# A change to a kernel

A Trainium2 kernel in raw Bass. Each change is traced through the code before it is run; then its result is given, and at the end why.

## The inputs

From the reference program:

~~~python
D_MODEL = 1024
BATCH = 1
SEQ = 512
DEPTH = 1
CHUNK = 64
MIX_WIDTH = D_MODEL
CONV_W = MIX_WIDTH // 2
LRU_W = MIX_WIDTH - CONV_W
N_CONV_HEADS = 8
N_LRU_HEADS = 8
CONV_HD = CONV_W // N_CONV_HEADS
LRU_HD = LRU_W // N_LRU_HEADS
SHORT_CONV_K = 3
LRU_CONV_K = 4
LRU_C = 8.0
N_IN = 3 * CONV_W + 2 * LRU_W
PEER_HEADS = 8
PEER_TOPK = 16
N_KEYS = 128
N_EXPERTS = N_KEYS * N_KEYS
PEER_DK = 128
PEER_DK_HALF = PEER_DK // 2
PEER_BLOCK = 128
EPS = 1e-6
MIX_WIDTH_2 = D_MODEL
MOBA_WIDTH = MIX_WIDTH_2 // 2
MOBA_HEAD_DIM = 64
MOBA_HEADS = MOBA_WIDTH // MOBA_HEAD_DIM
MOBA_BLOCK = 256
MOBA_TOPK = 3
QUERY_CHUNK = 128
GDN_WIDTH = MIX_WIDTH_2 - MOBA_WIDTH
GDN_HEAD_DIM = 128
GDN_HEADS = GDN_WIDTH // GDN_HEAD_DIM
GDN_CONV = 4
GDN_CHUNK = 64
IN_SPLITS = (MOBA_WIDTH,) * 4 + (GDN_WIDTH,) * 4 + (GDN_HEADS, GDN_HEADS)
IN_WIDTH = sum(IN_SPLITS)
RMS_EPS = 1e-6
NEG_INF = -1e30
_drawn_inputs = setup_inputs
def setup_inputs(seed=0):
    out = dict(first_inputs(seed))
    for name, value in second_inputs(seed + 1).items():
        if name != "x":
            out[name + "_2"] = value
    return out
def setup_inputs(seed=0):
    import zlib
    import numpy as np
    out = dict(_drawn_inputs(seed))
    spreads = {}
    factors = {'norm1_g': 3.989, 'b_r': 8.0, 'b_i': 8.0, 'gn_a': 7.615, 'gn_b': 7.588, 'norm2_g': 5.241}
    for name, (base, spread) in spreads.items():
        noise = np.random.default_rng([zlib.crc32(name.encode()), seed]).standard_normal(out[name].shape)
        drawn = base * np.exp(spread * noise) if base else spread * noise
        out[name] = __import__('jax').numpy.asarray(drawn.astype(out[name].dtype))
    for name, factor in factors.items():
        out[name] = (out[name] * factor).astype(out[name].dtype)
    return out
~~~

## The kernel

This version passes the check below. Parts that the changes do not touch are left out, as marked.

~~~python
from contextlib import ExitStack
import concourse.bass as bass
from concourse import mybir
P = 128
D = 1024
KC = D // P
T = 512
TB = T // P
F32 = mybir.dt.float32
F32R = mybir.dt.float32r
U32 = mybir.dt.uint32
ALU = mybir.AluOpType
# ... lines 13 to 20 left out
SPLIT = 2
# ... lines 22 to 33 left out
TOK_PER_UNIT = 8
TD = 384
GT = TD // P
TB_ORDER = (3, 0, 1, 2)
SLOTS = 128
BANDS = ((0, 2, 16, 0), (2, 2, 8, 32), (4, 4, 4, 48), (8, 8, 2, 64))
SUMS = 80
RING_U = 8
RING = 11
COLS = {}
_n = 0
for _name, _k in (("n1", 8), ("n2", 8), ("fin", 8), ("pre2", 8), ("post2", 8), ("gn", 8),
                  ("cbb", 4), ("br", 4), ("bi", 4), ("lam", 4), ("gdn", 1),
                  ("caw", 12), ("cbw", 16), ("c2w", 48), ("bada", 48), ("c", 8), ("alog", 4), ("dtb", 4)):
    COLS[_name] = _n
    _n += _k
N_COLS = _n
GH = 4
LEVELS = 7
MH = 8
def second_block_steps():
    steps = []
    slots = iter(range(MH * TB + 4))
    def attend():
# ... lines 58 to 68 stand in the diff
    for w in range(28):
        if 12 <= w < 20:
            steps.append(("square", w - 12))
        steps.append(("unit", w))
        if 1 <= w <= 12:
            steps.append(("tanh", w - 1))
        if w <= 12:
            steps.append(("conv", w))
        if 12 <= w < 20:
            steps.append(("sum", w - 12))
        if w == 13:
            steps.append(("rates", 0))
        if w == 14:
            steps.append(("rates_turned", 0))
        if w == 16:
            steps.append(("cumulate", 0))
        if 13 <= w <= 20:
            steps.append(("scale", w - 13))
        if w >= 20 and w % 2 == 0:
            steps.append(("rows", w // 2 - 10))
        if w >= 20 and w % 2 == 1:
            steps.append(("products", w // 2 - 10))
            steps.append(("decay", w // 2 - 10))
    steps.append(("unit", 28))
    fill = 29
    steps += [("mask", 0, 0), ("mask", 0, 1)]
    for level in range(LEVELS):
        for what, tb in (("M", 0), ("M", 1), ("X", 0), ("M", 2), ("X", 1), ("M", 3), ("X", 2), ("X", 3)):
            if (what, level) == ("X", 0):
                steps.append((what, level, tb))
            if what == "X":
                if fill < 32:
                    steps.append(("unit", fill))
                elif fill == 32:
                    steps += [("values", q) for q in range(TB)]
                    attend()
                elif not (level == 6 and tb % 2):
                    attend()
                fill += 1
            if (what, level) != ("X", 0):
                steps.append((what, level, tb))
            if (what, level, tb) in (("X", 5, 1), ("X", 6, 1)):
                steps.append(("tokens", level - 5))
            if what == "M" and 4 * level + tb + 2 < 4 * LEVELS:
                steps.append(("mask", level + (tb + 2) // 4, (tb + 2) % 4))
    for kind, n in (("solve", 0), ("tokens", 2), ("solve", 1), ("read", 0), ("scan", 0), ("tokens", 3), ("solve", 2),
                    ("read", 1), ("scan", 1), ("solve", 3), ("read", 2), ("scan", 2), ("read", 3), ("scan", 3)):
        steps.append((kind, n))
        if kind == "scan":
            steps.append(("gsquare", n))
            if n >= 2:
                steps.append(("groot", n - 2))
# ... lines 121 to 127 stand in the diff
    for c in range(KC):
        steps.append(("unit", 32 + c))
    steps.append(("msum", 0))
    return steps
STEPS2 = second_block_steps()
JOBS, READERS = {}, []
def _jobs():
    def job(name, readers=1):
        JOBS[name] = len(READERS)
        READERS.append(readers)
    for st in STEPS2:
        kind, n = st[0], st[1:]
        if kind == "rates":
            job(("ba",))
        if kind == "rates_turned":
            job(("bat",))
        if kind == "cumulate":
            job(("cum",))
        if kind == "products":
            job(("gcr", *n), 2)
            job(("br", *n))
            job(("kk", *n))
            job(("qk", *n))
        if kind == "M":
# ... lines 152 to 164 left out
        if kind == "scan":
            job(("o", *n))
            if n[0] < TB - 1:
# ... lines 168 to 186 left out
def build(nc, A, out):
    with ExitStack() as ctx:
# ... lines 189 to 192 left out
        PS = ctx.enter_context(nc.psum_tensor("PS", [P, 8, 512], F32))
# ... lines 194 to 247 left out
        tmp = region("tmp", 26648, 2, 512)
# ... lines 249 to 257 left out
        S = region("S", 0, TB * HEADS * 2, N_KEYS)
# ... lines 259 to 261 left out
        vt = region("vt", 0, TB, D)
# ... lines 263 to 278 left out
        bestv = region("bestv", 23312, TB * HEADS, TOPK)
        bestp = region("bestp", 19584, HEADS, TOPK, dt=U32)
        pickf = region("pickf", 19968, 2, 128)
        zs = region("zs", 23824, 2, TB * HEADS)
        routed_sb = [region(f"routed{i}", 20240 + 384 * i, 3, 128) for i in range(TB)]
# ... lines 284 to 293 left out
        AT = region("AT", 6144, TB, 512)
        IT = region("IT", 8192, TB, 512)
        Dm = region("Dm", 10240, TB, 512)
        DTm = region("DTm", 12288, TB, 512)
# ... lines 298 to 302 left out
        avt = raw[:, 2:4, :].rearrange("p a (b c) -> p (a b) c", b=2)
        aq = region("aq", 18432, 4, T)
        ak = region("ak", 20480, 4, T)
# ... lines 306 to 310 left out
        az = region("az", 24600, 4, T)
# ... lines 312 to 314 left out
        PT = [region("PT0", 24064, 1, 512)[:, 0, :], region("PT1", 30616, 1, 512)[:, 0, :]]
# ... lines 316 to 320 left out
        mx = region("mx", 0, KC, T)
# ... lines 322 to 365 left out
        tmp_ready = sem("tmp_ready")
        ahi_ready = sem("ahi_ready")
        alo_ready = sem("alo_ready")
# ... lines 369 to 429 left out
        s_full = sem("s_full")
# ... lines 431 to 437 left out
        p_dve = sem("p_dve")
# ... lines 439 to 457 left out
        tok_act = sem("tok_act")
        wu_ready = sem("wu_ready")
        vn_ready = sem("vn_ready")
        o_ready = sem("o_ready")
        state_ready = sem("state_ready")
        avt_ready = sem("avt_ready")
        z_th = sem("z_th")
        l_ready = sem("l_ready")
        nm_ready = sem("nm_ready")
        e_ready = sem("e_ready")
        p_ready = sem("p_ready")
        pt_ready = sem("pt_ready")
        om_ready = sem("om_ready")
        pv_done = sem("pv_done")
        kd_chain = sem("kd_chain")
        mx_ready = sem("mx_ready")
        out_ready = sem("out_ready")
        def bank(*name):
            return 2 + JOBS[name] % 4
        def wait_full(eng, *name):
            n = JOBS[name]
            eng.wait_ge(bank_full[n % 4], n // 4 + 1)
        def wait_free(eng, *name):
            n = JOBS[name]
# ... lines 482 to 488 stand in the diff
            return n + 1 if n < 8 else n - 7 if n < 24 else n - 15
        def freed_by(name):
            n = JOBS[name]
            return sum(READERS[n % 4:n + 1:4])
        def full(ins, *name):
            ins.then_inc(bank_full[JOBS[name] % 4], 1)
        def freed(ins, *name):
            ins.then_inc(bank_free[JOBS[name] % 4], 1)
        block = ctx.enter_context(nc.Block())
        NQ = N_KEYS // QUAD
        SCORED_AFTER = {2: 0, 4: 1, 6: 2}
        ADA_AFTER = {3: 4, 5: 5, U_OUT + 1: 6, U_OUT + 2: 7, U_OUT + 3: 8, U_OUT + 4: 9, U_Q + 2: 10, U_Q + 4: 11}
        Y_ORDER = (0, 1, 4, 5, 6, 2, 7, 3)
        Y_SQUARE = (11, 14, 15, 16, 17, 18, 19, 20)
        Y_SUM = (12, 15, 16, 17, 18, 19, 20, 20)
        Y_SCALE = (13, 16, 17, 18, 19, 20, 20, 20)
        GATE_BANKS = ((3, 4), (6, 7))
# ... lines 506 to 511 stand in the diff
        GATES_IN = [[g for g in range(TD // GROUP) if (N2 - N1 - 1) * g // (TD // GROUP) == k - 1] for k in range(N2 - N1)]
        FIRST_ROW = 10
        DOTS_A, DOTS_B = 72, 51
        POINTS = 3 * 18
        DOTS_IN_ROUTING = [4 + (POINTS - 4) * d // DOTS_A for d in range(DOTS_A)]
        DOTS_IN_U = [(TD // GROUP) * d // DOTS_B for d in range(DOTS_B)]
        SUMS_FROM, SUMS_TO = 3, 126
        SUMS_IN_V = [SUMS_FROM + (SUMS_TO - SUMS_FROM) * d // SLOTS for d in range(SLOTS)]
        def buffer(s):
            if s < DOTS_A:
                return (0, 1, 2, 3, 11, 12)[s % 6]
            return (s - DOTS_A) % RING_U if s < SLOTS else (s - SLOTS + RING_U) % RING
        def fetches(s):
            return sum(1 for n in range(s + 1) if buffer(n) == buffer(s))
        def reader_before(s):
            return max((n for n in range(s) if buffer(n) == buffer(s)), default=None)
        def consumed(s):
            if s < DOTS_A:
                return FIRST_ROW + 4 + (N1 - FIRST_ROW - 4) * s // DOTS_A
            if s < DOTS_A + DOTS_B:
                return N1 + 1 + (N2 - N1 - 1) * (s - DOTS_A) // DOTS_B
            if s < SLOTS:
                return N2 + (s - DOTS_A - DOTS_B) // 2
# ... lines 535 to 561 left out
        def _(sp_):
# ... lines 563 to 642 left out
            for w in range(8):
                if w == 2:
                    sp_.wait_ge(pv_done, MH * TB)
                    sp_.wait_ge(wu_ready, TB)
# ... lines 647 to 652 left out
        def _(pool):
# ... lines 654 to 711 left out
            def fetch(s):
# ... lines 713 to 718 left out
                elif DOTS_A <= s < SLOTS:
                    pool.wait_ge(routed_ready, GT)
                elif s >= SLOTS:
# ... lines 722 to 727 left out
            for n in range(2 * N_KEYS):
                if n < N_KEYS or n % 4 != 3:
                    lower(U_EU + n, n)
                while fetched < 2 * SLOTS and fetched_at(fetched) <= n:
# ... lines 732 to 741 left out
            for st in STEPS2:
                kind, n, tb = st[0], st[1], st[-1]
# ... lines 744 to 751 left out
                if kind == "mask":
                    if n == 0 and tb == 0:
                        pool.wait_ge(at_ready, TB)
                        pool.wait_ge(pool_made, 4)
                    if n or tb >= 2:
# ... lines 757 to 759 left out
                        else:
                            pool.wait_ge(d_ready, TB + before[1] + 1)
# ... lines 762 to 764 left out
        def _(pe):
            def linear(u, k, bank, r=None, split=None, order=range(KC), between=None, n_tok=T):
# ... lines 767 to 770 left out
                for i, c in enumerate(order):
                    if split is not None:
                        pe.wait_ge(alo_ready, split + i + 1)
                    for n, (w, x) in enumerate(((w_hi, act_hi), (w_lo, act_hi), (w_hi, act_lo))):
                        mm = pe.matmul(PS[:, bank, 0:n_tok], w[:, k % SPLIT, c * P:(c + 1) * P], x[:, c, 0:n_tok],
# ... lines 776 to 778 left out
                mm.then_inc(unit_done, 1)
# ... lines 780 to 782 left out
            def square_sum(first, c, count, index, mat):
# ... lines 784 to 786 left out
                mm = pe.matmul(PS[:, 6 + index % 2, :], mat[:, :], sq[:, (first + c) % 2, :],
                               start=(c == 0), stop=(c == count - 1))
                mm.then_inc(sq_used, 1)
# ... lines 790 to 792 left out
            def ada_half(h):
                pe.wait_ge(ada_acc, h + 1)
                for n in range(4):
                    mm = pe.matmul(PS[:, 5, 4 * h + n:4 * h + n + 1], acc[:, h % 2, n * P:(n + 1) * P], ones[:, 0:1],
                                   start=True, stop=True)
                mm.then_inc(ada_done, 1)
# ... lines 799 to 802 left out
            for u in range(U_OUT):
# ... lines 804 to 806 left out
                elif u >= 11:
# ... lines 808 to 849 left out
            def scores(n):
# ... lines 851 to 857 left out
                for e in range(2):
                    mm = pe.matmul(PS[:, 3 + n % 2, 256 * e:256 * e + 256], qT[:, 2 * hp + e, tb * P:(tb + 1) * P],
                                   keys[:, 2 * hp + e, :], start=True, stop=True)
                mm.then_inc(score_ps, 1)
# ... lines 862 to 872 left out
            for n in range(len(SCORED_AFTER), TB * 4):
                scores(n)
            pe.wait_ge(hsum_ready, 1)
            for c in range(KC):
                mm = pe.transpose(PS[:, 6 + c // 4, (c % 4) * P:(c % 4 + 1) * P], hsum[:, c, :], ident[:, :])
            mm.then_inc(htok_ps, 1)
# ... lines 879 to 888 left out
            def gate_group(g):
# ... lines 890 to 892 left out
                for t in range(GROUP):
                    n = (GROUP * g + t) % ONEHOT
                    mm = pe.matmul(PS[:, 2 + g % 3, t * P:(t + 1) * P], hot[:, n, 0, :], hot[:, n, 1, :],
                                   start=True, stop=True)
                mm.then_inc(gate_ps, 1)
            for k in range(N2 - N1):
# ... lines 899 to 901 left out
                if k == 0:
                    for tb in range(GT):
# ... lines 904 to 906 left out
                        for n in range(3):
                            mm = pe.transpose(PS[:, 2, n * P:(n + 1) * P], routed_sb[tb][:, n, :], ident[:, :])
                        mm.then_inc(route_ps, 1)
# ... lines 910 to 916 left out
            def experts(b, k, r=None, start=False, stop=False):
# ... lines 918 to 924 left out
                for q in range(GT):
                    for half in range(2):
                        own = slice(512 * half, 512 * half + 512)
                        for n, (x, w) in enumerate(((act_hi, w_hi), (act_hi, w_lo), (act_lo, w_hi))):
                            mm = pe.matmul(PS[:, 2 * q + half, :], coef(x, k)[:, q, :], w[:, k % SPLIT, own],
                                           start=(start and n == 0), stop=(stop and n == 2), skip_group_check=True)
                mm.then_inc(unit_done, 1)
# ... lines 932 to 940 left out
            for i, c in enumerate(X_ORDER):
                pe.wait_ge(vt_act, 4 if i >= 3 else 3)
                pe.wait_ge(vt_dve, 4 if i >= 4 else 2 if i else 1)
                for q in range(TB):
                    mm = pe.transpose(PS[:, X_BANK[c], q * P:(q + 1) * P], vt[:, q, c * P:(c + 1) * P], ident[:, :])
                mm.then_inc(tail_done, 1)
            pe.wait_ge(pool_made, 4)
            def heads(name, lhs, rhs, at=None):
                b = bank(*name)
                wait_free(pe, *name)
                for h in range(GH):
                    mm = pe.matmul(PS[:, b, h * P:(h + 1) * P], lhs(h), rhs(h), start=True, stop=True)
                full(mm, *name)
            def both_sums(i, c):
                if i == 0:
                    pe.wait_ge(fg_ready, 1)
                pe.wait_ge(sq_ready, 24 + i + 1)
                mm = pe.matmul(PS[:, 7, :], fin2[:, c, :], sq[:, i % 2, :], start=(i == 0), stop=(i == KC - 1))
                mm.then_inc(sq_used, 1)
                if i == KC - 1:
                    pe.wait_ge(sq_added, KC - 1)
                    pe.matmul(PS[:, 6, :], ones[:, :], xsq, start=True, stop=True).then_inc(sq_added, 1)
                    pe.wait_ge(sq_used, 24 + KC)
                    pe.wait_ge(sq_added, KC)
                    pe.nop().then_inc(sum_ready, 2)
            def turned(name, src, n=4):
                b = bank(*name)
                wait_free(pe, *name)
                for h in range(n):
                    mm = pe.transpose(PS[:, b, h * P:(h + 1) * P], src(h), ident[:, :])
                full(mm, *name)
            for st in STEPS2:
                kind, n, tb = st[0], st[1], st[-1]
                t = slice(tb * P, (tb + 1) * P)
                if kind == "unit":
                    if n == 0:
                        pe.wait_ge(x_ready, 11)
                    if n == 1:
# ... lines 979 to 986 stand in the diff
                           between=both_sums if n == 0 else None)
                if kind == "rates":
                    pe.wait_ge(ba_lo_r, 1)
                    pe.wait_ge(p_dve, 12)
                    wait_free(pe, "ba")
                    for c in range(KC):
                        for i, (w, x) in enumerate(((ba_hi, act_hi), (ba_lo, act_hi), (ba_hi, act_lo))):
                            mm = pe.matmul(PS[0:8, bank("ba"), :], w[:, c, :], x[:, c, :],
                                           start=(c == 0 and i == 0), stop=(c == KC - 1 and i == 2))
                    full(mm, "ba")
                if kind == "rates_turned":
                    pe.wait_ge(ba_row, 1)
                    wait_free(pe, "bat")
                    for q in range(TB):
                        mm = pe.transpose(PS[:, bank("bat"), 8 * q:8 * q + 8], th2[0:8, 0, q * P:(q + 1) * P], ident[0:8, 0:8])
                    full(mm, "bat")
                if kind == "sum":
                    squares(32 + n, 1, 12 + n, ones)
                if kind == "cumulate":
                    pe.wait_ge(rate_ready, 1)
                    wait_free(pe, "cum")
                    pe.matmul(PS[:, bank("cum"), 0:16], upper[:, :], rate, start=True, stop=True)
                    full(pe.matmul(PS[:, bank("cum"), 16:32], ones[:, :], rate, start=True, stop=True), "cum")
# ... lines 1010 to 1039 left out
                if kind == "scan":
                    if tb:
                        pe.wait_ge(vn_ready, tb)
                    else:
                        pe.wait_ge(wu_ready, 1)
                        pe.wait_ge(at_ready, TB)
                    vn = M1[:, tb % 2, :] if tb else AT[:, 0, :]
                    wait_free(pe, "o", tb)
                    for h in range(GH):
                        o = PS[:, bank("o", tb), h * P:(h + 1) * P]
                        if tb:
                            pe.matmul(o, cv[:, h, t], h4(state)[:, h, :], start=True, stop=False)
                        mm = pe.matmul(o, h4(IT[:, tb, :])[:, h, :], h4(vn)[:, h, :], start=(tb == 0), stop=True)
                    full(mm, "o", tb)
                    if tb < TB - 1:
                        pe.wait_ge(tok_act, tb + 1)
                        heads(("su", tb), lambda h: cv[:, 4 + h, t], lambda h: h4(vn)[:, h, :])
                if kind == "values":
                    pe.wait_ge(p_dve, 24)
                    turned(("av", tb), lambda m: av[:, m, t])
                if kind == "gturn":
                    for h in range(GH):
                        wait_free(pe, "gt", h)
                        for q in range(TB):
# ... lines 1064 to 1099 stand in the diff
        @block.scalar
        def _(act):
            chain = Chain(act, act_chain)
            def upper_part(u, k, r=None):
                at = (lambda v: v) if r is None else (lambda v: r + v)
                if r is None:
                    act.wait_ge(raw_in[k % RAW], 16 * (u // RAW + 1))
                else:
                    act.wait_ge(raw_in[k % RAW], r * (16 // RAW) + 16 * (u // RAW + 1))
                if r is not None or u >= SPLIT:
                    act.wait_ge(unit_done, at(u - SPLIT + 1))
                act.activation(w_hi[:, k % SPLIT, :], raw[:, k % RAW, :], ACT.Copy).then_inc(hi_split, 1)
            def square(n, src):
                if n >= 2:
                    act.wait_ge(sq_used, n - 1)
                act.activation(sq[:, n % 2, :], src, ACT.Square).then_inc(sq_ready, 1)
            def root(index, width):
                act.wait_ge(sum_ready, index + 1)
                if index >= 2:
                    act.wait_ge(rinv_ready, index - 1)
                act.activation(rms[:, index % 2, :], PS[:, 6 + index % 2, :], ACT.Sqrt, bias=eps,
                               scale=1.0 / width).then_inc(rms_ready, 1)
            def operand(n, shift=None, chunk=None):
                act.wait_ge(tmp_ready, made(n))
                if shift is None:
                    act.activation(act_hi[:, n % 8 if chunk is None else chunk, :], tmp[:, n % 2, :], ACT.Copy).then_inc(ahi_ready, 1)
                else:
                    act.activation(act_hi[:, n % 8 if chunk is None else chunk, :], tmp[:, n % 2, :], ACT.Identity, bias=shift).then_inc(ahi_ready, 1)
# ... lines 1128 to 1139 left out
            act.activation(ba_hi[:, :, :].rearrange("p c n -> p (c n)"), ba_w[:, :], ACT.Copy).then_inc(ba_hi_r, 1)
            act.wait_ge(lam_neg, 1)
            act.activation(sp[1], sp[0], ACT.Exp, scale=-1.0).then_inc(lam_exp, 1)
            for u in range(U_OUT):
# ... lines 1144 to 1146 left out
                if kind == "xr":
                    act.activation(xrp[:, m, 3:515], PS[:, u % 3, :], ACT.Copy).then_inc(z_act, 1)
                if kind == "gr":
                    act.activation(gg[:, m, :], PS[:, u % 3, :], ACT.Gelu).then_inc(z_act, 1)
                if kind == "xa":
                    if m >= 2:
                        act.wait_ge(z_dve, 2 * (m - 2) + 1)
                    act.activation(xa[:, m % 2, :], PS[:, u % 3, :], ACT.Copy).then_inc(z_act, 1)
# ... lines 1155 to 1178 left out
            def y_upper(i):
                act.wait_ge(y_scaled, i + 1)
                act.activation(act_hi[:, Y_ORDER[i], :], y[:, Y_ORDER[i], :], ACT.Copy).then_inc(ahi_ready, 1)
# ... lines 1182 to 1198 left out
            def score_copy(n):
                act.wait_ge(score_ps, n + 1)
                act.activation(S[:, 4 * n:4 * n + 4, :].rearrange("p a b -> p (a b)"), PS[:, 3 + n % 2, :],
                               ACT.Copy).then_inc(score_sb, 1)
            for c in range(8):
                act.wait_ge(unit_done, U_Q + c + 1)
                upper_part(U_Q + c + SPLIT, U_Q + c + SPLIT)
                act.activation(qT[:, c, :], PS[:, (U_Q + c) % 3, :], ACT.Copy).then_inc(q_sb, 1)
                if c in SCORED_AFTER:
                    score_copy(SCORED_AFTER[c])
            for n in range(len(SCORED_AFTER), TB * 4):
# ... lines 1210 to 1241 left out
            act.wait_ge(ex_in, TB)
            act.activation(bestv[:, :, :], bestv[:, :, :], ACT.Exp).then_inc(ex_out, 1)
            for tb in range(GT):
                act.wait_ge(route_ps, tb + 1)
                act.activation(routeT[:, 0:2, tb * P:(tb + 1) * P], PS[:, 2, 0:256].rearrange("p (a b) -> p a b", a=2),
                               ACT.Copy).then_inc(route_sb, 1)
                act.activation(weight_ps[:, tb * P:(tb + 1) * P], PS[:, 2, 256:384], ACT.Copy).then_inc(route_sb, 1)
            def gate_copy(g, b):
                act.wait_ge(gate_ps, g + 1)
                t0 = (GROUP * g) % WT
                act.activation(stage_w[:, b, :].rearrange("p (j t) -> p j t", t=WT)[:, :, t0:t0 + GROUP],
                               PS[:, 2 + g % 3, :].rearrange("p (t j) -> p j t", t=GROUP), ACT.Copy).then_inc(gate_sb, 1)
# ... lines 1254 to 1268 left out
            def upper_coef(n, k, r=None):
                act.wait_ge(craw_ready, n + 1 if r is None else r + (n + 1))
                act.activation(coef(act_hi, k), craw[:, k % 2, :].rearrange("p (q t) -> p q t", q=GT),
                               ACT.Copy).then_inc(chi_ready, 1)
# ... lines 1273 to 1293 left out
            for b in VT_ACT:
                act.activation(turned_from(b), PS[:, b, :], ACT.Copy).then_inc(vt_act, 1)
            act.wait_ge(fg_ready, 1)
            for i, c in enumerate(X_ORDER):
                act.wait_ge(x_ready, 8 + i + 1)
                act.activation(act_hi[:, c, :], xres[:, c, :], ACT.Copy, scale=fgain[:, c:c + 1]).then_inc(ahi_ready, 1)
                if i >= 2:
                    act.wait_ge(sq_added, max(1, i - 2))
                square(24 + i, xres[:, c, :])
            root(10, D)
            upper_part(U_IN2 + 2, 2)
            act.wait_ge(mean_ready, 2)
            act.activation(rms[:, 1, :], tmp[:, 1, :], ACT.Sqrt, bias=eps).then_inc(rms_ready, 1)
            upper_part(U_IN2 + 3, 3)
            for st in STEPS2:
                kind, n, tb = st[0], st[1], st[-1]
                t = slice(tb * P, (tb + 1) * P)
                if kind == "unit":
                    act.wait_ge(unit_done, U_IN2 + n + 1)
                    if n >= 2 and U_IN2 + n + SPLIT < U_END:
                        upper_part(U_IN2 + n + SPLIT, n + SPLIT)
                    if 24 <= n < 32:
                        if n >= 26:
                            act.wait_ge(z_done, n - 25)
                        act.wait_ge(p_dve, n + 1)
# ... lines 1319 to 1325 stand in the diff
                        act.wait_ge(cv_ready, n - 1)
                    act.activation(th2[:, n % 2, :], cvp(n), ACT.Tanh).then_inc(th_ready, 1)
                if kind == "square":
                    act.wait_ge(cv_ready, n + 1)
                    square(32 + n, cv[:, n, :])
                if kind == "sum":
                    root(12 + n, 1)
                if kind == "rates_turned":
                    act.wait_ge(ba_sb, 1)
                    b3 = ba.rearrange("p (q n) -> p q n", n=8)
                    act.activation(beta.rearrange("p (q n) -> p q n", n=4), b3[:, :, 0:4], ACT.Tanh, scale=0.5).then_inc(rate_out, 1)
                    act.activation(ealog, col("alog", 0, 4), ACT.Exp).then_inc(rate_out, 1)
                    act.wait_ge(rate_in, 1)
                    act.activation(dexp, dax, ACT.Exp, scale=-1.0).then_inc(rate_out, 1)
                if kind == "cumulate":
                    act.wait_ge(cum_in, 1)
                    act.activation(egcum, gcum, ACT.Exp).then_inc(cum_out, 1)
                if kind == "decay":
                    wait_full(act, "gcr", tb)
                    if tb:
                        act.wait_ge(at_ready, tb)
                    act.wait_ge(dl_ready, tb + 1)
                    freed(act.activation(AO[:, 1, :], PS[:, bank("gcr", tb), :], ACT.Exp), "gcr", tb)
                    act.activation(AO[:, 0, :], AO[:, 0, :], ACT.Exp).then_inc(dt_ready, 1)
                if kind == "M" and n:
                    wait_full(act, "m", n, tb)
                    act.wait_ge(d_ready, 4 * n + tb + 3)
                    ins = act.activation(M1[:, tb % 2, :], PS[:, bank("m", n, tb), :], ACT.Copy)
# ... lines 1354 to 1356 left out
                if kind == "tokens":
                    wait_full(act, "kt", tb)
                    act.wait_ge(tok_dve, tb + 1)
                    for h in range(GH):
                        ins = act.activation(cv[:, 4 + h, t], PS[:, bank("kt", tb), h * P:(h + 1) * P], ACT.Copy,
# ... lines 1362 to 1366 left out
                if kind == "solve":
                    wait_full(act, "wt", tb)
                    freed(act.activation(Dm[:, tb, :], PS[:, bank("wt", tb), :], ACT.Copy), "wt", tb)
                    wait_full(act, "u", tb)
                    act.activation(AT[:, tb, :], PS[:, bank("u", tb), :], ACT.Copy).then_inc(wu_ready, 1)
                    act.wait_ge(wu_ready, tb + 1)
                    freed(act.nop(), "u", tb)
                if kind == "scan":
                    wait_full(act, "o", tb)
                    act.activation(otok[:, :, t], h4(PS[:, bank("o", tb), :]), ACT.Copy).then_inc(o_ready, 1)
                    act.wait_ge(o_ready, tb + 1)
                    freed(act.nop(), "o", tb)
                if kind == "values":
                    wait_full(act, "av", tb)
                    if tb == 0:
                        act.wait_ge(*lowered(U_OUT2 - 1))
                    act.activation(avt[:, tb, :], PS[:, bank("av", tb), :], ACT.Copy).then_inc(avt_ready, 1)
                    act.wait_ge(avt_ready, tb + 1)
                    freed(act.nop(), "av", tb)
                if kind == "gsquare":
                    if n == 0:
                        act.wait_ge(bank_full[JOBS[("o", 0)] % 4], JOBS[("o", 0)] // 4 + 1)
                    for h in range(GH):
                        if n:
                            act.wait_ge(gsq_ready, 4 * (n - 1) + h + 1)
                        act.activation(gscratch[:, h, :], otok[:, h, t], ACT.Square,
                                       accum_out=gsum[:, 4 * n + h:4 * n + h + 1]).then_inc(gsq_ready, 1)
                if kind == "groot":
                    own = slice(0, 12) if n == 0 else slice(12, 16)
                    act.wait_ge(gsq_ready, own.stop)
# ... lines 1397 to 1407 stand in the diff
                    act.activation(PT[n % 2][:, 0:w], PS[:, 7, 0:w], ACT.Copy).then_inc(pt_ready, 1)
                if kind == "pv" and n % 8 == 7:
                    operand(32 + n // 8, chunk=n // 8)
                if kind == "gout":
                    act.wait_ge(pv_done, MH * TB)
                    for h in range(GH):
                        act.wait_ge(gn_done, h + 1)
                        act.activation(act_hi[:, 4 + h, :], gres[:, h, :], ACT.Copy).then_inc(ahi_ready, 1)
            root(20, D)
        @block.vector
        def _(dve):
            chain = Chain(dve, dve_chain)
            v = nc.vector
            def log1p(z, x, t1, t2, acc):
                chain.link(v.tensor_scalar(t1, x, 2.0, None, ALU.add))
                chain.link(v.reciprocal(t2, t1))
                chain.link(v.tensor_tensor(z, x, t2, ALU.mult))
                chain.link(v.tensor_tensor(t1, z, z, ALU.mult))
                chain.link(v.tensor_scalar(acc, t1, 1.0 / 19, 1.0 / 17, ALU.mult, ALU.add))
                for n in range(15, 0, -2):
                    chain.link(v.tensor_tensor(acc, acc, t1, ALU.mult))
                    chain.link(v.tensor_scalar(acc, acc, 1.0 / n, None, ALU.add))
                chain.link(v.tensor_tensor(acc, acc, z, ALU.mult))
                chain.link(v.tensor_scalar(acc, acc, 2.0, None, ALU.mult))
# ... lines 1432 to 1437 left out
            def scaled(n, src, gain):
                v.scalar_tensor_tensor(out=tmp[:, n % 2, :], in0=src, scalar=gain, in1=rinv, op0=ALU.mult,
                                       op1=ALU.mult).then_inc(tmp_ready, 1)
            def rest(n, shift=None, chunk=None):
# ... lines 1442 to 1444 left out
                v.scalar_tensor_tensor(out=act_lo[:, k, :], in0=tmp[:, n % 2, :],
# ... lines 1446 to 1604 left out
            own = slice(TD, T)
# ... lines 1606 to 1613 left out
            def dots_here(p):
                if p:
                    while place[1] < DOTS_A and DOTS_IN_ROUTING[place[1]] == place[0]:
# ... lines 1617 to 1695 left out
            own = slice(HEADS * GT, HEADS * GT + HEADS)
            chain.post(v.tensor_tensor(routed_sb[GT][:, 2, :].rearrange("p (h k) -> p h k", h=HEADS), bestv[:, own, :],
                                       zs[:, 1, own].unsqueeze(2).to_broadcast([P, HEADS, TOPK]), ALU.mult))
            for tb in range(GT):
                own = slice(HEADS * tb, HEADS * tb + HEADS)
                v.tensor_tensor(routed_sb[tb][:, 2, :].rearrange("p (h k) -> p h k", h=HEADS), bestv[:, own, :],
                                zs[:, 1, own].unsqueeze(2).to_broadcast([P, HEADS, TOPK]), ALU.mult).then_inc(routed_ready, 1)
            def one_hots(g):
                if g >= 4:
                    dve.wait_ge(gate_ps, g - 3)
                at = slice(GROUP * g, GROUP * g + GROUP)
                n = slice(GROUP * g % ONEHOT, GROUP * g % ONEHOT + GROUP)
# ... lines 1708 to 1725 left out
            for g in range(TD // GROUP):
                one_hots(g)
                while done < DOTS_A + DOTS_B and DOTS_IN_U[done - DOTS_A] == g:
# ... lines 1729 to 1748 left out
            for b in range(N_KEYS + 2):
# ... lines 1750 to 1762 left out
                while summed < SLOTS and SUMS_IN_V[summed] == b:
# ... lines 1764 to 1797 left out
            v.scalar_tensor_tensor(out=tmp[:, 0, :], in0=PS[:, 7, :], scalar=1.0 / D, in1=rinv, op0=ALU.mult,
                                   op1=ALU.mult).then_inc(mean_ready, 1)
            dve.wait_ge(mean_ready, 1)
            v.tensor_tensor(tmp[:, 1, :], tmp[:, 0, :], rinv, ALU.mult).then_inc(mean_ready, 1)
# ... lines 1802 to 1813 left out
            for st in STEPS2:
                kind, n, tb = st[0], st[1], st[-1]
                t = slice(tb * P, (tb + 1) * P)
                if kind == "conv":
                    if n < 12:
# ... lines 1819 to 1823 left out
                        v.tensor_tensor(cin[:, n % 2, 3:515], PS[:, unit_bank(n), :], rr, ALU.mult).then_inc(p_dve, 1)
                    if n < 12:
                        w = [hc2w[:, 12 * k + n:12 * k + n + 1] for k in range(4)]
                        dve.wait_ge(p_dve, n + 1)
# ... lines 1828 to 1839 left out
                if kind == "unit" and 12 <= n < 32:
                    dve.wait_ge(unit_done, U_IN2 + n + 1)
                    if n < 16:
                        v.scalar_tensor_tensor(out=aq[:, n - 12, :], in0=PS[:, n % 2, :], scalar=0.125, in1=rr,
                                               op0=ALU.mult, op1=ALU.mult).then_inc(p_dve, 1)
                    else:
                        dst = ak[:, n - 16, :] if n < 20 else av[:, n - 20, :] if n < 24 else \
                            az[:, n - 24, :] if n < 28 else dz[n - 28]
                        if n == 31:
                            dve.wait_ge(conv_done, 12)
                        v.tensor_tensor(dst, PS[:, n % 2, :], rr, ALU.mult).then_inc(p_dve, 1)
                if kind == "unit" and n >= 32:
                    c = n - 32
                    dve.wait_ge(mx_ready, c + 1)
                    chain.link(v.tensor_tensor(sq[:, min(c, 1), :], mx[:, c, :], mx[:, c, :], ALU.mult))
# ... lines 1855 to 1858 left out
                if (kind == "unit" and 25 <= n < 32) or (kind == "values" and n == 0):
                    k = n - 25 if kind == "unit" else 7
                    dve.wait_ge(z_th, k + 1)
                    dve.wait_ge(p_dve, 25 + k)
                    dst = az[:, k, :] if k < 4 else dz[k - 4]
                    v.scalar_tensor_tensor(out=dst, in0=tmp[:, k % 2, :], scalar=1.0, in1=dst,
# ... lines 1865 to 1871 left out
                if kind == "rates_turned":
# ... lines 1873 to 1877 left out
                    chain.link(v.tensor_tensor(dx.rearrange("p (q n) -> p q n", n=4), b3[:, :, 4:8],
                                               col("dtb", 0, 4).unsqueeze(1).to_broadcast([P, TB, 4]), ALU.add))
# ... lines 1880 to 1886 left out
                    chain.link(v.tensor_tensor(dacc.rearrange("p (q n) -> p q n", n=4), dacc.rearrange("p (q n) -> p q n", n=4),
                                               ealog.unsqueeze(1).to_broadcast([P, TB, 4]), ALU.mult))
# ... lines 1889 to 1971 left out
                if kind == "scan":
                    if tb < TB - 1:
                        wait_full(dve, "su", tb)
                        if tb == 0:
                            dve.wait_ge(p_dve, 32)
# ... lines 1977 to 1985 left out
                            chain.wait()
                        freed(dve.nop(), "su", tb)
                        dve.nop().then_inc(state_ready, 1)
                if kind == "groot":
                    own = slice(0, 12) if n == 0 else slice(12, 16)
                    dve.wait_ge(g_root, n + 1)
                    chain.link(v.reciprocal(gsum[:, own], grms[:, own]))
                    for k in range(own.start, own.stop):
                        o = otok[:, k % 4, (k // 4) * P:(k // 4 + 1) * P]
                        v.tensor_scalar(o, o, gsum[:, k:k + 1], None, ALU.mult).then_inc(g_scaled, 1)
                if kind == "gturn":
                    dve.wait_ge(wu_ready, TB)
                    for h in range(GH):
                        wait_full(dve, "gt", h)
                        v.scalar_tensor_tensor(out=gres[:, h, :], in0=PS[:, bank("gt", h), :], scalar=hgdn, in1=dz[h],
                                               op0=ALU.mult, op1=ALU.mult).then_inc(gn_done, 1)
                    dve.wait_ge(gn_done, GH)
                    for h in range(GH):
                        freed(dve.nop(), "gt", h)
                if kind == "gout":
                    dve.wait_ge(pv_done, MH * TB)
                    for h in range(GH):
                        dve.wait_ge(ahi_ready, 36 + h + 1)
# ... lines 2009 to 2015 stand in the diff
                        dve.wait_ge(avt_ready, TB)
                    if n >= 3:
# ... lines 2018 to 2028 stand in the diff
                if kind == "pv" and n % 8 == 7:
                    m = n // 8
                    dve.wait_ge(pv_done, n + 1)
                    if m == 0:
# ... lines 2033 to 2039 stand in the diff
                    rest(32 + m, chunk=m)
            dve.wait_ge(x1_ready, 8)
            dve.wait_ge(gn_done, GH)
            invert(20)
            for c in range(8):
                chain.link(v.scalar_tensor_tensor(out=mx[:, c, :], in0=mx[:, c, :], scalar=col("post2", c), in1=rinv,
                                                  op0=ALU.mult, op1=ALU.mult))
                v.scalar_tensor_tensor(out=xres[:, c, :], in0=xres[:, c, :], scalar=col("fin", c), in1=mx[:, c, :],
                                       op0=ALU.mult, op1=ALU.add).then_inc(out_ready, 1)
def units(w, order=None):
    import numpy as np
    n = w.shape[1] // P
    u = w.reshape(KC, P, n, P).transpose(2, 1, 0, 3).reshape(n, P, D)
    return np.ascontiguousarray(u if order is None else u[order])
def kernel(**inputs):
    import numpy as _np
    import concourse.bacc as _bacc
    from concourse import mybir as _mybir
    from concourse.bass_utils import run_bass_kernel_spmd as _run
    a = {k: _np.asarray(v) for k, v in inputs.items()}
    w_in = list(range(12, 20)) + [b * 4 + m for m in range(4) for b in (2, 1, 0)]
    e = {
        "x": a["x"][0].T,
# ... lines 2063 to 2091 left out
~~~

## The check

Each version is built for the chip and then run in the instruction-level simulator with its race detector on. The run must end, and the outputs must be finite and agree with the reference within bounds. A version can fail by a data race, a semaphore race, a deadlock, NaN or inf, wrong values, a read of memory that it has not written, or a refusal by the build. The simulator fills memory that was never written with NaN and refuses most reads of bytes that still belong to an earlier tile.

## Change 1, to the kernel above

~~~diff
--- before.py
+++ after.py
@@ -58,11 +58,13 @@
         i = next(slots, None)
         if i is None:
             return
-        if i >= 4:
+        if i >= 4 and i % 2:
             steps.append(("pv", i - 4))
         if 3 <= i < MH * TB + 3:
             steps.append(("turn", i - 3))
         if i < MH * TB:
+            if i % 2 == 0:
+                steps.append(("both_logits", i))
             steps.append(("logits", i))
         if 1 <= i <= MH * TB:
             steps.append(("probs", i - 1))
@@ -121,7 +123,7 @@
         if kind in ("tokens", "read", "scan"):
             attend()
     steps.append(("gturn", 0))
-    while len([st for st in steps if st[0] == "pv"]) < MH * TB:
+    while len([st for st in steps if st[0] == "pv"]) < MH * TB // 2:
         attend()
     steps.append(("gout", 0))
     assert next(slots, None) is None, "the attention is not over"
@@ -482,7 +484,7 @@
             if n >= 4:
                 eng.wait_ge(bank_free[n % 4], sum(READERS[n % 4:n:4]))
         def unit_bank(n):
-            return n % 4 if n < 12 else n % 2
+            return n % 4 if n < 12 else n % 2 if n < 32 else (n + 1) % 2
         def cvp(n):
             return PS[:, 4 + n % 2, :]
         def made(n):
@@ -506,6 +508,7 @@
         X_ORDER = (0, 1, 2, 3, 4, 5, 6, 7)
         X_BANK = (6, 7, 0, 1, 2, 3, 4, 5)
         VT_ACT, VT_DVE = (0, 2, 4, 1), (6, 7, 3, 5)
+        S_BANK = (6, 1)
         GATES = 5
         N1 = 75
         N2 = 122
@@ -979,8 +982,10 @@
                         pe.wait_ge(x_ready, 16)
                     if 4 <= n < 32:
                         pe.wait_ge(p_dve, n - (3 if n < 12 else 1))
-                    if 32 <= n < 34:
-                        pe.wait_ge(om_ready, 3 + n - 32)
+                    if n == 32:
+                        pe.wait_ge(l_ready, MH * TB)
+                    elif n == 33:
+                        pe.wait_ge(om_ready, 4)
                     elif n >= 34:
                         pe.wait_ge(mx_ready, n - 33)
                     linear(U_IN2 + n, n, unit_bank(n), split={0: 24, 32: 32}.get(n), order=X_ORDER if n == 0 else range(KC),
@@ -1064,36 +1069,39 @@
                             pe.wait_ge(g_scaled, 4 * q + h + 1)
                             mm = pe.transpose(PS[:, bank("gt", h), q * P:(q + 1) * P], otok[:, h, q * P:(q + 1) * P], ident[:, :])
                         full(mm, "gt", h)
-                if kind == "logits":
-                    m, e, qb = n // 8, n // 4 % 2, n % 4
+                if kind == "both_logits":
+                    m, qb = n // 8, n // 2 % 4
                     if n:
                         pe.wait_ge(l_ready, n)
                     else:
                         pe.wait_ge(rms_ready, 20)
                         pe.wait_ge(p_dve, 20)
-                    s64 = slice(64 * e, 64 * e + 64)
-                    pe.matmul(PS[:, 6, 0:(qb + 1) * P], aq[s64, m, qb * P:(qb + 1) * P],
-                              ak[s64, m, 0:(qb + 1) * P], start=True, stop=True).then_inc(s_full, 1)
+                        pe.wait_ge(p_dve, 32)
+                    for e in range(2):
+                        s64 = slice(64 * e, 64 * e + 64)
+                        pe.matmul(PS[:, S_BANK[e], 0:(qb + 1) * P], aq[s64, m, qb * P:(qb + 1) * P],
+                                  ak[s64, m, 0:(qb + 1) * P], start=True, stop=True).then_inc(s_full, 1)
                 if kind == "turn":
                     pe.wait_ge(p_ready, n + 1)
                     if n:
                         pe.wait_ge(pt_ready, n)
-                    for kb in range(n % 4 + 1):
+                    for kb in range(n // 2 % 4 + 1):
                         mm = pe.transpose(PS[:, 7, kb * P:(kb + 1) * P], L[:, n % 3, kb * P:(kb + 1) * P], ident[:, :])
                     mm.then_inc(pt_full, 1)
                 if kind == "pv":
-                    m, e, qb = n // 8, n // 4 % 2, n % 4
-                    if n == 0:
+                    m, qb = n // 8, n // 2 % 4
+                    if n == 1:
                         pe.wait_ge(p_dve, 32)
                         pe.wait_ge(avt_ready, TB)
-                    if n % 8 == 0 and m >= 2:
-                        pe.wait_ge(om_ready, m - 1)
+                    if n % 8 == 1 and m:
+                        pe.wait_ge(om_ready, m)
                     pe.wait_ge(pt_ready, n + 1)
                     for kb in range(qb + 1):
-                        mm = pe.matmul(PS[64 * e:64 * e + 64, m % 2, qb * P:(qb + 1) * P],
-                                       avt[:, kb, P * m + 64 * e:P * m + 64 * e + 64], PT[n % 2][:, kb * P:(kb + 1) * P],
-                                       start=(kb == 0), stop=(kb == qb))
-                    mm.then_inc(pv_done, 1)
+                        for e in range(2):
+                            mm = pe.matmul(PS[64 * e:64 * e + 64, 0, qb * P:(qb + 1) * P],
+                                           avt[:, kb, P * m + 64 * e:P * m + 64 * e + 64], PT[e][:, kb * P:(kb + 1) * P],
+                                           start=(kb == 0), stop=(kb == qb))
+                    mm.then_inc(pv_done, 2)
                 if kind == "msum":
                     pe.wait_ge(mix_squared, 1)
                     pe.matmul(PS[:, 6, :], ones[:, :], sq[:, 0, :], start=True, stop=True).then_inc(sum_ready, 1)
@@ -1319,7 +1327,7 @@
                         src = az[:, n - 24, :] if n < 28 else dz[n - 28]
                         act.activation(tmp[:, n % 2, :], src, ACT.Tanh, scale=0.5).then_inc(z_th, 1)
                     if n >= 32:
-                        act.activation(mx[:, n - 32, :], PS[:, n % 2, :], ACT.Copy).then_inc(mx_ready, 1)
+                        act.activation(mx[:, n - 32, :], PS[:, unit_bank(n), :], ACT.Copy).then_inc(mx_ready, 1)
                 if kind == "tanh":
                     act.wait_ge(conv_done, n + 1)
                     if n >= 2:
@@ -1397,11 +1405,11 @@
                     act.activation(grms[:, own], gsum[:, own], ACT.Sqrt, bias=eps, scale=1.0 / P).then_inc(g_root, 1)
                 if kind == "logits":
                     act.wait_ge(nm_ready, n + 1)
-                    w = (n % 4 + 1) * P
+                    w = (n // 2 % 4 + 1) * P
                     act.activation(L[:, n % 3, 0:w], L[:, n % 3, 0:w], ACT.Exp, bias=nmax[:, n:n + 1],
                                    accum_out=psum_[:, n:n + 1]).then_inc(e_ready, 1)
                 if kind == "turn":
-                    w = (n % 4 + 1) * P
+                    w = (n // 2 % 4 + 1) * P
                     act.wait_ge(pt_full, n + 1)
                     if n >= 2:
                         act.wait_ge(pv_done, n - 1)
@@ -2009,7 +2017,7 @@
                         v.tensor_tensor(act_lo[:, 4 + h, :], gres[:, h, :], act_hi[:, 4 + h, :].bitcast(F32),
                                         ALU.subtract).then_inc(alo_ready, 1)
                 if kind == "logits":
-                    m, e, qb = n // 8, n // 4 % 2, n % 4
+                    m, qb, e = n // 8, n // 2 % 4, n % 2
                     w = (qb + 1) * P
                     dve.wait_ge(s_full, n + 1)
                     if n == 0:
@@ -2018,11 +2026,11 @@
                         dve.wait_ge(pt_full, n - 2)
                     slope = 2.0 ** -(2 * m + e + 1)
                     v.scalar_tensor_tensor(out=L[:, n % 3, 0:w], in0=ND[:, 512 - w:512], scalar=slope,
-                                           in1=PS[:, 6, 0:w], op0=ALU.mult, op1=ALU.add).then_inc(l_ready, 1)
+                                           in1=PS[:, S_BANK[e], 0:w], op0=ALU.mult, op1=ALU.add).then_inc(l_ready, 1)
                     dve.wait_ge(l_ready, n + 1)
                     v.tensor_reduce(nmax[:, n:n + 1], L[:, n % 3, 0:w], AX_X, ALU.max, negate=True).then_inc(nm_ready, 1)
                 if kind == "probs":
-                    w = (n % 4 + 1) * P
+                    w = (n // 2 % 4 + 1) * P
                     dve.wait_ge(e_ready, n + 1)
                     chain.link(v.reciprocal(prec[:, n:n + 1], psum_[:, n:n + 1]))
                     v.tensor_scalar(L[:, n % 3, 0:w], L[:, n % 3, 0:w], prec[:, n:n + 1], None, ALU.mult).then_inc(p_ready, 1)
@@ -2033,7 +2041,7 @@
                         dve.wait_ge(z_done, 8)
                     else:
                         dve.wait_ge(alo_ready, 32 + m)
-                    v.scalar_tensor_tensor(out=tmp[:, m % 2, :], in0=PS[:, m % 2, :], scalar=0.5, in1=az[:, m, :],
+                    v.scalar_tensor_tensor(out=tmp[:, m % 2, :], in0=PS[:, 0, :], scalar=0.5, in1=az[:, m, :],
                                            op0=ALU.mult, op1=ALU.mult).then_inc(tmp_ready, 1)
                     dve.wait_ge(tmp_ready, made(32 + m))
                     dve.nop().then_inc(om_ready, 1)
~~~

### Trace

1. The hunks, in order.
   - `attend`: `pv` only for odd `i`; `both_logits` added before `logits` for even `i`.
   - The closing loop counts to `MH * TB // 2` = 16.
   - `unit_bank`: units 32 and up take `(n + 1) % 2`.
   - `S_BANK = (6, 1)`.
   - PE unit 32 waits `l_ready` 32, and unit 33 waits `om_ready` 4.
   - PE `both_logits`: banks 6 and 1, `s_full` twice, first trip also `p_dve` 32.
   - PE `turn`: block count from `n // 2 % 4`.
   - PE `pv`: both halves into bank 0, `PT[e]`, `pv_done` +2, `om_ready` m.
   - ACT: `mx` copy from `unit_bank(n)`; widths of `logits` and `turn`.
   - DVE: `m, qb, e` re-derived, `S_BANK[e]`, `probs` width, `tmp` read from bank 0.

2. Slots. `slots` gives i = 0..35. `pv` comes at i = 5, 7, ..., 35 as n = 1, 3, ..., 31, which is 16 steps. `turn` gets 0..31 at i = 3..34, `both_logits` gets 0, 2, ..., 30, `logits` 0..31, and `probs` 0..31 at i = 1..32. The sixteenth `pv` is at i = 35, the last slot, so the loop ends and `next(slots, None) is None` holds.

3. Do the pv totals fit every wait? Each step does `mm.then_inc(pv_done, 2)`, so `pv_done` reads n + 1 after `pv` n. DVE's `pv_done, n + 1` at n = 7, 15, 23, 31 asks 8, 16, 24, 32. The waits on `MH * TB` = 32 in the SP queue and in `gout` are met only by the last step. All four `n % 8 == 7` values are odd, so the ACT and DVE branches still fire. The increment is on the second-half matmul, issued last; the Trainium skill's page on TensorE says matmuls complete in program order, so it covers both halves.

4. Index map. n = 0: m 0, qb 0, e 0. n = 1: qb 0, e 1. n = 13: m = 1, qb = 2, e = 1. n = 31: m 3, qb 3, e 1. The widths on ACT (`logits`, `turn`), DVE (`logits`, `probs`) and the PE block count all use `n // 2 % 4`. `slope` uses `2 * m + e + 1` with e = `n % 2`, and PE's e-loop fills `S_BANK[e]` from rows 64e. The columns `nmax[:, n:n + 1]` and `psum_[:, n:n + 1]` are keyed by n on both sides. Each head and query block occurs once.

5. Score banks, first trip. Bank 1 was last filled by unit 31 (31 % 2 = 1), and DVE reads it in the `v.tensor_tensor(dst, PS[:, n % 2, :], rr, ...)` that raises `p_dve` to 32. The step list puts units 29, 30 and 31 before the first `attend()`, which comes at `fill == 32`. The new `pe.wait_ge(p_dve, 32)` therefore orders bank 1 after its reader. Bank 6 and bank 7 held the sums for roots up to index 19; `rms_ready` 20 is kept. DVE reaches unit 31 without needing any later PE step, as `conv_done` 12 is from w = 11.

6. Later trips. Slot 2: PE waits `l_ready` 2, raised by the DVE reads of banks 6 and 1 for n = 0 and 1. Slot 14 waits for 14, slot 30 for 30; each covers both banks. DVE `logits` n waits `s_full` n + 1: for n = 14 it needs 15, met by the first matmul of the pair (bank 6), while the second may still be writing bank 1. Different banks do not collide. For n = 15 it needs 16, met by the second.

7. The two logits matmuls use rows 0..63 and 64..127, hence different row tiles that may overlap in time. Do they share a bank? The PSUM rules forbid concurrent row tiles on one bank; here the destinations are 6 and 1. The next PE instructions on each use full-row or waited banks.

8. The L ring. `logits` n writes `L[n % 3]`; the old contents belong to n − 3, and DVE waits `pt_full` n − 2, meaning turn n − 3 finished. That turn is in the same slot i = n, ahead of `both_logits` in PE order. No cycle: turn n − 3 needs `p_ready` n − 2, from `probs` n − 3 in slot n − 2.

9. PT buffers. ACT turn n writes `PT[n % 2]` after `pv_done` n − 1. For n = 2 that is 1, reachable only when `pv` 1 makes it 2, and `pv` 1 was the reader of PT[0] and PT[1]. For n = 3 it is 2, the same step. For n = 16 it is 15, needing `pv` 15 (count 16), which sits in slot 19 ahead of turn 16 on PE. For n = 31 it is 30, from `pv` 29. In the other direction, `pv` n waits `pt_ready` n + 1, which also covers the even copy n − 1 on ACT's ordered queue. ACT's turn n is in slot n + 3 and `pv` n in n + 4: no circular wait.

10. Bank 0 under `pv`. First use at n = 1 waits `p_dve` 32, after the DVE read of unit 30. Between column pairs, `pv` 9 waits `om_ready` 1, `pv` 17 waits 2, `pv` 25 waits 3. `om_ready` m is a DVE nop behind `tmp_ready`, whose writer is the instruction reading bank 0. DVE reaches it in slot 11 for m = 0, while PE asks in slot 13. Within slot 11, DVE needs `pv_done` 8, `z_done` 8 and ACT's `operand`, none of which depends on slot 13.

11. Interleaved accumulation. For qb = 3 the order is kb 0 (e 0, e 1), kb 1 (e 0, e 1) and on. Two groups are open in bank 0 at once; does the second `start` clear the first's bits? e 0 writes partitions 0..63, e 1 writes 64..127. The Trainium skill's PSUM page makes the zero region one bank times the 32-partition quadrants written, and calls groups in different quadrants independent. So the clear for e 1 touches only quadrants 2 and 3. A later qb clears bits but keeps finished columns' data. A builder or simulator group check that ignored partitions would object; no printed line shows such a rule, though `skip_group_check` exists elsewhere.

12. Operand shapes: lhsT is `avt` [128, 64], rhs `PT[e]` [128, 128], output 64 partitions starting at 0 or 64, in one bank. Logits contract 64 rows into at most 512 columns, one full bank. These are the earlier forms.

13. Output units. Unit 32 goes to bank 1, after `l_ready` 32, so after DVE's last read there. The removed `om_ready` 3 guarded bank 0, which unit 32 no longer touches; its operands are still paced by `split` 32, asking `alo_ready` 33..40. Unit 33 goes to bank 0 after `om_ready` 4, the last bank 0 read. Unit 34 is bank 1 again after `mx_ready` 1, the ACT copy of unit 32; unit 39 is bank 0 after `mx_ready` 6, the copy of unit 37. ACT copies from `unit_bank(n)`, and DVE's later work reads `mx`.

14. Other occupants of banks 0, 1, 6: jobs use `2 + JOBS % 4`, so 2..5. `msum` writes bank 6 after the output units, hence after the `l_ready` 32 wait. The `avt` region lies in `raw[:, 2:4]`; SP refills only after `pv_done` 32, still the final value. `both_logits` matches no printed job or queue branch but PE's.

15. Weighing. No printed step leads to a race, a cycle or a wrong index. The riskiest new access is the score write into bank 1, closed by `pe.wait_ge(p_dve, 32)` and afterwards by `l_ready, n`; next is the interleaved pair in bank 0, closed by the quadrant rule. The remaining doubt is an unseen group check. The version is expected to pass.

Verdict before the run: it passes the check (chance of passing: 82 in 100).

### Result

The version passed the check. It also gave the right result on a Trainium2 chip.

## Why change 1 passed

A near version failed with a data race:

~~~text
PsumBankConflict: PSUM bank conflict (core 0): DVE READ(PS) and the earlier PE WRITE(PS) both use PSUM bank 0, partitions 0-31, and nothing orders them: the earlier instruction is PE instruction #8262 and engine DVE is only synchronized with PE instructions through #8261.
Prior Instruction I-7728 :  PE Matmult wait:S[alo_ready]>=33 out=[dt.float32@PS_set:[[4096, 128], [1, 512]]] in=[dt.float32r@act_hi_set:[[4096, 128], [1, 512]], dt.float32r@w_hi_set:[[2048, 128], [1, 128]]] start_tensor_calc=True stop_tensor_calc=False tile_size=(128, 128) tile_position=(0, 0) 
[cut]
~~~

From that version to this one:

~~~diff
--- before.py
+++ after.py
@@ -485,5 +485,5 @@
                 eng.wait_ge(bank_free[n % 4], sum(READERS[n % 4:n:4]))
         def unit_bank(n):
-            return n % 4 if n < 12 else n % 2
+            return n % 4 if n < 12 else n % 2 if n < 32 else (n + 1) % 2
         def cvp(n):
             return PS[:, 4 + n % 2, :]
@@ -983,6 +983,8 @@
                     if 4 <= n < 32:
                         pe.wait_ge(p_dve, n - (3 if n < 12 else 1))
-                    if 32 <= n < 34:
-                        pe.wait_ge(om_ready, 3 + n - 32)
+                    if n == 32:
+                        pe.wait_ge(l_ready, MH * TB)
+                    elif n == 33:
+                        pe.wait_ge(om_ready, 4)
                     elif n >= 34:
                         pe.wait_ge(mx_ready, n - 33)
@@ -1326,5 +1328,5 @@
                         act.activation(tmp[:, n % 2, :], src, ACT.Tanh, scale=0.5).then_inc(z_th, 1)
                     if n >= 32:
-                        act.activation(mx[:, n - 32, :], PS[:, n % 2, :], ACT.Copy).then_inc(mx_ready, 1)
+                        act.activation(mx[:, n - 32, :], PS[:, unit_bank(n), :], ACT.Copy).then_inc(mx_ready, 1)
                 if kind == "tanh":
                     act.wait_ge(conv_done, n + 1)
~~~

The easiest place to break was the handover of PSUM bank 0 from attention to the output units. Every `pv` step now accumulates in `PS[..., 0, ...]`, and DVE reads it four times as `in0=PS[:, 0, :]`, the last for m = 3. That read is followed by the fourth `om_ready` increment.

The near version kept `n % 2`, so unit 32 wrote bank 0 behind `pe.wait_ge(om_ready, 3 + n - 32)`, which is 3. That covers m = 0, 1, 2 only. Its message names a PE Matmult with `wait:S[alo_ready]>=33` and `start_tensor_calc=True`. This fits the first matmul of unit 32, since `split=32` gives 32 + 0 + 1. The DVE read is likely the m = 3 one, synchronized with PE through #8261, likely the last `pv` matmul, while the write is #8262.

Here `(n + 1) % 2` sends unit 32 to bank 1, whose score reads are finished at `l_ready` 32. Unit 33 takes bank 0 behind `pe.wait_ge(om_ready, 4)`. ACT copies from `unit_bank(n)`, so it follows the swap. The deciding rule is the message's: two engines on one bank and the same partitions must be ordered. The Trainium skill's PSUM page states it per bank and quadrant.

The trace in hindsight. The forecast was right. Step 13 decided it: unit 32 in bank 1 after `l_ready` 32, unit 33 in bank 0 after `om_ready` 4. Step 10 supplies the shared bank 0 and its four reads.

Step 8 is false in "in the same slot i = n, ahead of `both_logits` in PE order" for odd n: slot n then holds no `both_logits`, and the pair n − 1 was issued in slot n − 1, before turn n − 3. Its conclusion survives, because that pair waits only for `l_ready` n − 1.

The pass settles the group-check doubt of steps 11 and 15 for the simulator, and the correct chip result supports the quadrant rule. Step 14 on job banks and `raw` leaned partly on lines left out.

To carry over. When double-buffered accumulators are merged into one PSUM bank, recount the semaphore value that each next user of that bank waits for. It must cover the last read of the merged bank, and any consumer must follow a changed bank mapping.
